# A change to a kernel

A Trainium2 kernel in raw Bass. Each change is traced through the code before it is run; then its result is given, and at the end why.

## The inputs

From the reference program:

~~~python
D_MODEL = 1024
BATCH = 1
SEQ = 256
DEPTH = 2
HEAD_DIM = 64
EPS = 1e-6
A_HEADS = 8
A_PATTERNS = ((128, 1), (512, 4), (2048, 16))
B_Q_HEADS = 8
B_KV_HEADS = 2
B_GROUP = B_Q_HEADS // B_KV_HEADS
B_WINDOW = 128
ATTN_BLOCK = 128
ROPE_THETA = 500000.0
ROT_DIM = HEAD_DIM // 4
C_HEADS = 8
C_KEY_DIM = D_MODEL // C_HEADS
C_VAL_DIM = D_MODEL // C_HEADS
C_CHUNK = 64
D_FF = (7 * D_MODEL) // 2
N_EXPERTS = 8
TOP_K = 2
MOE_BLOCK = 128
N_EVEN = (DEPTH + 1) // 2
N_ODD = DEPTH // 2
A_WIDTH = A_HEADS * HEAD_DIM
B_Q_WIDTH = B_Q_HEADS * HEAD_DIM
B_KV_WIDTH = B_KV_HEADS * HEAD_DIM
IN_ATTN = 3 * A_WIDTH + B_Q_WIDTH + 2 * B_KV_WIDTH
MIX_ATTN = A_WIDTH + B_Q_WIDTH
C_K_WIDTH = C_HEADS * C_KEY_DIM
C_V_WIDTH = C_HEADS * C_VAL_DIM
IN_REC = 2 * C_K_WIDTH + 2 * C_V_WIDTH
kernel_name = "hybrid_dilated_swa_hgrn2_moe"
~~~

The reference program's inputs, by name, type and shape:

~~~text
x: float32 [1, 256, 1024]
positions: int32 [1, 256]
g_mix: float32 [2, 1024]
g_ffn: float32 [2, 1024]
g_final: float32 [1024]
w_in_attn: float32 [1, 1024, 2304]
w_out_attn: float32 [1, 1024, 1024]
attn_sinks: float32 [1, 8]
w_in_rec: float32 [1, 1024, 4096]
rec_lower_bounds: float32 [2, 1024]
rec_norm_g: float32 [1, 1024]
w_out_rec: float32 [1, 1024, 1024]
w_gate_dense: float32 [1, 1024, 3584]
w_up_dense: float32 [1, 1024, 3584]
w_down_dense: float32 [1, 3584, 1024]
w_router: float32 [1, 1024, 8]
w_gate_moe: float32 [1, 8, 1024, 3584]
w_up_moe: float32 [1, 8, 1024, 3584]
w_down_moe: float32 [1, 8, 3584, 1024]
~~~

## The kernel

This version passes the check below. Parts that the changes do not touch are left out, as marked.

~~~python
from contextlib import ExitStack
import numpy as np
import concourse.bass as bass
from concourse import mybir
ALU = mybir.AluOpType
ACT = mybir.ActivationFunctionType
AX = mybir.AxisListType
F32 = mybir.dt.float32
F32R = mybir.dt.float32r
I32 = mybir.dt.int32
U32 = mybir.dt.uint32
U8 = mybir.dt.uint8
P = 128
TT = 2
TOK = P * TT
D = 1024
KC = D // P
# ... lines 18 to 24 left out
FF = 3584
NE = 8
CAP = 128
HALF = CAP // 2
UNIT = 2048
BLK = 512
RAW = 7
SPL = 3
FB = FF // BLK
FCH = FF // P
FFN_UNITS = 4 * FB + FCH // 2
# ... lines 36 to 40 left out
GATE, UP, TR, YB = 0, 2, 4, 6
# ... lines 42 to 51 left out
LAST = ((TR, TR + 1), (GATE, UP))
SMALL_FROM = 5
BEFORE_LOOP = ((0, False), (5, True), (1, False))
LOOP_PLACE = 2
BEHIND_LOOP = ((6, True), (3, False), (7, True), (4, False))
LAST_PLACE = 4
FIRST_BLOCK = (0, 4, 5, 2, 15, 1, 3, 14)
OVER_BLOCK = 6
LAST_BLOCK = FIRST_BLOCK[LAST_PLACE]
# ... lines 61 to 66 stand in the diff
    return 6 * g if g > 1 else 5 * g
OUT_R = ((0, 1), (6, 7))
class Tally:
    def __init__(self):
        self.count, self.per, self.var, self.rounds = {}, {}, None, 0
    def at(self, key, less=0):
        c = self.count.get(key, 0) - less
        p = self.per.get(key, 0)
# ... lines 75 to 78 left out
    def enter(self, var, per):
        self.var, self.per, self.start = var, per, dict(self.count)
    def leave(self, rounds):
        for k in set(self.count) | set(self.per):
            got = self.count.get(k, 0) - self.start.get(k, 0)
            assert got == self.per.get(k, 0), (k, got, self.per.get(k, 0))
# ... lines 85 to 93 left out
def build(nc, x, positions, g_mix, g_ffn, g_final, w_in_attn, w_out_attn, attn_sinks, w_in_rec,
          rec_lower_bounds, rec_norm_g, w_out_rec, w_gate_dense, w_up_dense, w_down_dense,
          w_router, w_gate_moe, w_up_moe, w_down_moe, out):
    ctx = ExitStack()
    with ctx:
# ... lines 99 to 102 left out
        raw = sb("raw", [P, RAW, UNIT])
        w_hi = sb("w_hi", [P, SPL, UNIT], F32R)
        w_lo = sb("w_lo", [P, SPL, UNIT], F32R)
        X = sb("X", [P, TT, D])
        U = sb("U", [P, TT, D])
        t_hi = sb("t_hi", [P, KC, TOK], F32R)
        t_lo = sb("t_lo", [P, KC, TOK], F32R)
# ... lines 110 to 112 left out
        ident = sb("ident", [P, P])
# ... lines 114 to 128 left out
        wr = sb("wr", [P, KC, NE])
# ... lines 130 to 151 left out
        bank = [ctx.enter_context(nc.psum_tensor(f"bank{i}", [P, BLK], F32)) for i in range(8)]
# ... lines 153 to 174 left out
        H = w_at(0, TT * FF).rearrange("p (t f) -> p t f", t=TT)
# ... lines 176 to 215 left out
        unit_done = sem("unit_done")
        full = [sem(f"full{i}") for i in range(8)]
        free = [sem(f"free{i}") for i in range(8)]
# ... lines 219 to 264 left out
        for b in range(FB):
# ... lines 266 to 276 left out
        U0 = len(stream)
        assert FFN_UNITS % RAW == 0 and FFN_UNITS % SPL == 0
        FILLS = {GATE: 4, GATE + 1: 3 + 1, UP: 4, UP + 1: 3 + 1, TR: 4, TR + 1: 3, YB: 1, YB + 1: 1}
        FULLS = {GATE + 1: 1, UP + 1: 1, TR: 4, TR + 1: 3}
        ROUND = dict([(f"fill{b}", c) for b, c in FILLS.items()] + [(f"full{b}", c) for b, c in FULLS.items()],
                     unit=FFN_UNITS)
# ... lines 283 to 288 left out
        def _(sp):
# ... lines 290 to 293 left out
            def load(src, k):
                seen = n.step("unit")
                if k >= RAW:
                    sp.wait_ge(lo_done, n.at("unit", RAW))
# ... lines 298 to 304 left out
                    sp.dma_start(dst[:, 0:2, :], src[:, 0:2, :]).then_inc(head_in, 16)
                    sp.dma_start(dst[:, 2:4, :], src[:, 2:4, :]).then_inc(loaded[0], 16)
                    return
                sp.dma_start(dst, src).then_inc(loaded[k % RAW], 16)
            for k, src in enumerate(stream):
# ... lines 310 to 321 stand in the diff
            def load_phase(e_down, e_next):
                at = U0 + GU
                for pair in range(2 * FB):
                    load_pair(e_next, pair, at)
                    at += 2
                    if pair >= LAG:
                        load(expert_unit(GU + pair - LAG, e_down), at)
                        at += 1
                for j in range(2 * FB - LAG, DOWN):
                    load(expert_unit(GU + j, e_down), at)
                    at += 1
            for pair in range(2 * FB):
                load_pair(0, pair, U0 + 2 * pair)
# ... lines 335 to 341 left out
            with sp.Fori(0, before) as i:
                n.enter(i, {"unit": FFN_UNITS})
                load_phase(sp.value_load(turn_of[0:1, bass.ds(i, 1)], min_val=0, max_val=NE - 1),
                           sp.value_load(turn_of[0:1, bass.ds(i + 1, 1)], min_val=0, max_val=NE - 1))
                n.leave(before)
            e_down = sp.value_load(turn_of[0:1, bass.ds(before, 1)], min_val=0, max_val=NE - 1)
# ... lines 348 to 351 left out
            for j in range(DOWN):
                load(expert_unit(GU + j, e_down), U0 + GU + j)
            ov = out[0].rearrange("(t p) d -> p t d", p=P)
            for t in range(TT):
                for m, ready in ((1, out_done), (0, out_left)):
                    ms = slice(m * BLK, (m + 1) * BLK)
# ... lines 358 to 361 left out
        def _(pool):
            pool.memset(ident[:], 0.0).then_inc(pool_seq, 1)
# ... lines 364 to 368 left out
            pool.affine_select(out=ident[:], in_=ident[:], compare_op=ALU.not_equal, fill=1.0, base=0,
# ... lines 370 to 385 left out
            for q in range(NE):
                pool.memset(tab[:, 0, q:q + 1], float(FIRST_BLOCK[q] * CAP - 1)).then_inc(tab_set, 1)
# ... lines 388 to 392 left out
            pool.memset(tab[:, 2, 0:SMALL_FROM], float(CAP)).then_inc(tab_set, 1)
            pool.memset(tab[:, 2, SMALL_FROM:NE], float(HALF)).then_inc(tab_set, 1)
# ... lines 395 to 405 left out
            pool.wait_ge(unit_done, 20)
            pool.memset(zeros, 0.0).then_inc(zero_set, 1)
            pool.wait_ge(zero_set, 1)
            for r in range(1, 2 * NE):
                pool.dma_start(sent[r * CAP:(r + 1) * CAP, :], zeros).then_inc(zeroed, 16)
            for r in (*range(OVER_BLOCK, OVER_BLOCK + NE), LAST_BLOCK):
                pool.dma_start(done[r * CAP:(r + 1) * CAP, :], zeros).then_inc(zeroed, 16)
            for q in range(SMALL_FROM, NE):
                r = FIRST_BLOCK[q] * CAP + HALF
                pool.dma_start(done[r:r + HALF, :], zeros[0:HALF]).then_inc(zeroed, 16)
            pool.wait_ge(zeroed, 16 * ZEROED)
            pool.dma_start(sent[2 * NE * CAP:, :], zeros).then_inc(y_stored, 16)
# ... lines 418 to 426 left out
            for j in range(4):
                pool.wait_ge(qp_done, j + 1)
                pair = [w[:, j * BLK:(j + 1) * BLK].rearrange("p (n two) -> p n two", two=2) for w in (qT, kT)]
# ... lines 430 to 503 left out
            pool.tensor_copy(gl[:].rearrange("p (t o) -> p t o", o=1),
                             gates[:, :, bass.ds(e_last, 1)]).then_inc(last_done, 1)
# ... lines 506 to 508 left out
            def fetch(lower, upper):
                pool.wait_ge(rows_sent, 16 * 2 * TT)
                pool.dma_start(xrow[0:HALF], sent_h[:, bass.ds(lower, 1), :]).then_inc(row_block, 16)
                pool.dma_start(xrow[HALF:CAP], sent_h[:, bass.ds(upper, 1), :]).then_inc(row_block, 16)
# ... lines 513 to 515 left out
            def store_small(half_block, halves_before):
                pool.dma_start(done_h[:, bass.ds(half_block, 1), :], ybuf[0:HALF]).then_inc(half_stored, 16)
# ... lines 518 to 525 left out
            pool.wait_ge(unit_done, U0 + GU - 1)
# ... lines 527 to 530 left out
            pool.wait_ge(unit_done, rounds_past)
# ... lines 532 to 538 left out
            with pool.Fori(0, before) as i:
                pool.wait_ge(unit_done, i * FFN_UNITS + (rounds_past + FFN_UNITS))
# ... lines 541 to 544 left out
                pool.dma_start(done_v[:, bass.ds(i + FIRST_BLOCK[LOOP_PLACE - 1], 1), :], ybuf).then_inc(y_stored, 16)
            for q in range(4):
                past = rounds_past + FFN_UNITS * (1 + q)
                if q < 3:
                    pool.wait_ge(unit_done, before * FFN_UNITS + past)
                    fetch(ahead_of[q + 1][0] + 1, ahead_of[q + 1][1] + 1)
                results_ready(before + (2 + q))
                if q == 0:
                    pool.dma_start(done_v[:, bass.ds(before + FIRST_BLOCK[LOOP_PLACE - 1], 1), :], ybuf).then_inc(y_stored, 16)
                elif q == 2:
                    pool.dma_start(done_v[:, bass.ds(ahead_of_third + 1, 1), :], ybuf).then_inc(y_stored, 16)
# ... lines 556 to 573 left out
        def _(act):
# ... lines 575 to 578 left out
            def wait_full(b):
                n.step(f"fill{b}")
                act.wait_ge(full[b], n.step(f"full{b}"))
            def wait_units(k, *banks):
                saw_product(*banks)
                act.wait_ge(unit_done, unit_at(k))
# ... lines 585 to 587 left out
            def saw_product(*banks):
                for b in banks:
                    n.step(f"fill{b}")
            def drained(*banks):
                for b in banks:
                    act.wait_ge(free[b], n.at(f"fill{b}"))
# ... lines 594 to 597 left out
            def split_to(k):
                while n.count.get("half", 0) < 2 * k:
                    at = n.count["half"] = n.count.get("half", 0) + 1
                    u, r = (at + 1) // 2, ((at + 1) // 2 - 1) % RAW
                    if at % 2:
                        n.step("unit")
                        n.step(f"loaded{r}", 16)
                        if u > 1:
                            act.wait_ge(loaded[r], n.at(f"loaded{r}"))
                        else:
                            act.wait_ge(head_in, 16)
                        if u > SPL:
                            act.wait_ge(unit_done, n.at("unit", SPL))
                        half = slice(0, UNIT // 2)
                        act.activation(w_hi[:, (u - 1) % SPL, half], raw[:, r, half], ACT.Copy).then_inc(hi_half, 1)
                    else:
                        if u == 1:
                            act.wait_ge(loaded[0], 16)
                        half = slice(UNIT // 2, UNIT)
                        act.activation(w_hi[:, (u - 1) % SPL, half], raw[:, r, half], ACT.Copy).then_inc(hi_done, 1)
# ... lines 618 to 656 left out
            def place(nb, b):
                to, src = proj_place(nb, 0, bank[b])
                act.activation(to, src, ACT.Copy, scale=ss[:, 0, 4:5]).then_inc(free[b], 1)
# ... lines 660 to 680 left out
            for s in range(AH + BH + 3):
                if s == 6:
                    wait_units(9, 3)
                    for t in range(TT):
                        to, src = proj_place(4, t, bank[3][:, t * 256:(t + 1) * 256])
# ... lines 686 to 735 left out
            def ffn_dense(base):
                for b in range(FB):
                    split_to(base + 4 * b + 5)
                    wait_units(base + 4 * b + 2, GATE, GATE + 1)
                    for t in range(TT):
                        act.activation(H[:, t, b * BLK:(b + 1) * BLK], bank[GATE + t][:], ACT.Silu,
                                       scale=ss[:, 1, 4 + t:5 + t]).then_inc(free[GATE + t], 1)
# ... lines 743 to 751 left out
            def hidden_hi(g):
                wait_full(TR + g % 2)
                act.activation(h_hi[:, g % 2, :], bank[TR + g % 2][:], ACT.Copy).then_inc(hh_done, 1)
            def hidden_beside(g):
                wait_full(TR + g % 2)
# ... lines 757 to 765 left out
            for j in range(4):
                saw_product(j)
                drained(j)
                if j == 0:
                    saw_product(6)
# ... lines 771 to 774 left out
            for j in range(4):
                saw_product(4 + j)
                drained(4 + j)
                act.activation(qT[:, j * BLK:(j + 1) * BLK], qT[:, j * BLK:(j + 1) * BLK],
                               ACT.Silu).then_inc(sg_done, 1)
                split_to(min(61 + j, 63) + SPL)
            def evict(nb):
                saw_product(2 * nb % 4, 2 * nb % 4 + 1)
                act.wait_ge(unit_done, 63 + 2 * nb + 2)
                cs = slice(nb % 2 * BLK, (nb % 2 + 1) * BLK)
                for t in range(TT):
                    act.activation((V if nb < 2 else U)[:, t, cs], bank[2 * nb % 4 + t][:],
                                   ACT.Copy if nb < 2 else ACT.Silu,
# ... lines 788 to 798 left out
            for i in range(LEVELS + 1):
                saw_product(level_bank(i, 0), level_bank(i, 1))
# ... lines 801 to 811 left out
            next_stage(3, 24, U0, OUT_R[0] + OUT_R[1])
            saw(0, 1)
            split_to(U0 + AHEAD)
# ... lines 815 to 818 left out
            def gather_hi(rows_t):
                for m, b in enumerate((GATE + 1, UP + 1)):
                    wait_full(b)
                    for c in range(4):
                        k = 4 * m + c
                        act.activation(rows_t[:, k, 0:CAP], bank[b][:, c * P:(c + 1) * P], ACT.Copy,
                                       scale=col[:, 24 + k:25 + k]).then_inc(th_done, 1)
# ... lines 826 to 837 stand in the diff
                act.wait_ge(unit_done, unit_at(to - SPL))
                if small:
                    hidden_beside(g)
                    split_to(to + 2)
                    hidden_hi_small(g)
                else:
                    hidden_hi(g)
            def left_results():
                act.wait_ge(y_stored, n.step("stored", 16))
                wait_units(start + FFN_UNITS, YB, YB + 1)
# ... lines 848 to 862 stand in the diff
                    hidden_hi(1)
                else:
                    split_to(start + behind_pair(2 * FB - 1) + SPL)
                    act.wait_ge(unit_done, unit_at(start + behind_pair(2 * FB - 1)))
                    gather_hi(t_hi)
# ... lines 868 to 875 stand in the diff
                phase(small)
                n.rounds += 1
            act.wait_ge(rounds_in, 1)
            before = act.value_load(nrounds[0:1, 0:1], min_val=1, max_val=NE + 1)
            with act.Fori(0, before) as i:
# ... lines 881 to 885 left out
            for _, small in BEHIND_LOOP[:-1]:
                phase(small, small and n.rounds == 5)
                n.rounds += 1
            hidden_hi(0)
            for g in range(2, 7):
                split_to(start + 2 * (g - 2) + 2 + SPL)
                act.wait_ge(unit_done, unit_at(start + 2 * (g - 2) + 2))
# ... lines 893 to 897 left out
            act.wait_ge(unit_done, unit_at(start + DOWN))
            act.activation(y_hi[1], bank[YB + 1][:].rearrange("p (c n) -> p c n", c=4), ACT.Copy).then_inc(yh_done, 1)
            saw_product(YB, YB + 1)
            def part_square(t, m):
                saw(LAST[t][m])
                drained(LAST[t][m])
                ms = slice(m * BLK, (m + 1) * BLK)
# ... lines 905 to 920 left out
        def _(dve):
# ... lines 922 to 925 left out
            def wait_full(b):
                n.step(f"fill{b}")
                dve.wait_ge(full[b], n.step(f"full{b}"))
            def wait_units(k, *banks):
                saw_product(*banks)
                dve.wait_ge(unit_done, unit_at(k))
# ... lines 932 to 934 left out
            def saw_product(*banks):
                for b in banks:
                    n.step(f"fill{b}")
            def drained(*banks):
                for b in banks:
                    dve.wait_ge(free[b], n.at(f"fill{b}"))
# ... lines 941 to 944 left out
            def split_to(k):
                while n.count.get("half", 0) < 2 * k:
                    at = n.count["half"] = n.count.get("half", 0) + 1
                    u = (at + 1) // 2
                    s, r = (u - 1) % SPL, (u - 1) % RAW
                    if at % 2:
                        dve.wait_ge(hi_half, n.step("unit"))
                        half = slice(0, UNIT // 2)
                        dve.tensor_tensor(w_lo[:, s, half], raw[:, r, half], w_hi[:, s, half].bitcast(F32),
                                          ALU.subtract).then_inc(lo_half, 1)
                    else:
                        dve.wait_ge(hi_done, n.at("unit"))
                        half = slice(UNIT // 2, UNIT)
                        dve.tensor_tensor(w_lo[:, s, half], raw[:, r, half], w_hi[:, s, half].bitcast(F32),
                                          ALU.subtract).then_inc(lo_done, 1)
# ... lines 960 to 985 left out
            dve.wait_ge(full[6], 1)
# ... lines 987 to 989 left out
            dve.wait_ge(full[7], 1)
# ... lines 991 to 1047 left out
            def place(nb, b):
                to, src = proj_place(nb, 1, bank[b])
                dve.tensor_scalar(to, src, ss[:, 0, 5:6], None, ALU.mult).then_inc(free[b], 1)
# ... lines 1051 to 1086 left out
            for s in range(AH + BH + 3):
# ... lines 1088 to 1093 left out
                if s < AH + BH:
                    k, g = s % 3, s >= AH
                    if s >= 3:
                        dve.wait_ge(full[PB], n.at(f"full{PB}"))
# ... lines 1098 to 1146 left out
            def add_halves(nb, banks):
                for c in range(2):
                    for t in range(TT):
                        cs = slice(c * 256, (c + 1) * 256)
                        xb = X[:, t, nb * BLK + c * 256:nb * BLK + (c + 1) * 256]
                        dve.tensor_tensor(xb, xb, bank[banks[t]][:, cs], ALU.add).then_inc(
# ... lines 1153 to 1156 left out
            def hidden_lo(g):
                wait_full(TR + g % 2)
                dve.wait_ge(hh_done, n.step("hh"))
                dve.tensor_tensor(h_lo[:, g % 2, :], bank[TR + g % 2][:], h_hi[:, g % 2, :].bitcast(F32),
                                  ALU.subtract).then_inc(free[TR + g % 2], 1)
            def hidden_sum(g):
                wait_full(TR + g % 2)
# ... lines 1164 to 1166 left out
            def hidden_lo_small(g):
                dve.wait_ge(hh_done, n.step("hh"))
                dve.tensor_tensor(h_pack[:, g % 2, :, 1, :], summed[:, g % 2], h_pack[:, g % 2, :, 0, :].bitcast(F32),
                                  ALU.subtract).then_inc(free[TR + g % 2], 1)
# ... lines 1171 to 1183 left out
            def h_block(b, t, up_bank, gate_bank, rs=None):
                drained(gate_bank)
                hb = H[:, t, b * BLK:(b + 1) * BLK]
                if rs is None:
                    dve.tensor_tensor(hb, hb, bank[up_bank][:], ALU.mult).then_inc(free[up_bank], 1)
                else:
                    dve.scalar_tensor_tensor(hb, bank[up_bank][:], rs, hb, ALU.mult, ALU.mult).then_inc(free[up_bank], 1)
            base = 13
            for b in range(FB):
# ... lines 1193 to 1203 left out
                wait_units(base + 4 * b + 4, UP, UP + 1)
# ... lines 1205 to 1213 left out
            wait_units(base + FFN_UNITS, YB + 1, GATE + 1)
# ... lines 1215 to 1318 left out
            def o_scaled(hf):
                drained(2 * hf, 2 * hf + 1)
                for t in range(TT):
                    f4 = 2 * t + hf
                    for c in range(4):
                        hd = 4 * hf + c
                        uv = U[:, t, hd * P:(hd + 1) * P]
# ... lines 1326 to 1401 left out
            def gather_lo(rows_t):
                for m, b in enumerate((GATE + 1, UP + 1)):
                    wait_full(b)
                    dve.wait_ge(th_done, n.step("th", 4))
                    for c in range(4):
                        k = 4 * m + c
                        ins = dve.scalar_tensor_tensor(
                            rows_t[:, k, CAP:2 * CAP], bank[b][:, c * P:(c + 1) * P], col[:, 24 + k:25 + k],
                            rows_t[:, k, 0:CAP].bitcast(F32), ALU.mult, ALU.subtract)
                    ins.then_inc(free[b], 1)
# ... lines 1412 to 1422 stand in the diff
                if small:
                    hidden_sum(g)
                    split_to(to + 2)
                    hidden_lo_small(g)
                else:
                    hidden_lo(g)
            def right_results():
                dve.wait_ge(y_stored, n.step("stored", 16))
                wait_units(start + FFN_UNITS, YB, YB + 1)
# ... lines 1432 to 1441 stand in the diff
                    hidden_lo(1)
                else:
# ... lines 1444 to 1454 stand in the diff
            dve.wait_ge(rounds_in, 1)
            before = dve.value_load(nrounds[0:1, 0:1], min_val=1, max_val=NE + 1)
            with dve.Fori(0, before) as i:
                n.enter(i, dict(ROUND, th=8, hh=7, stored=16))
                phase(False)
# ... lines 1460 to 1462 left out
            for _, small in BEHIND_LOOP[:-1]:
                phase(small, small and n.rounds == 5)
# ... lines 1465 to 1477 left out
            saw_product(YB, YB + 1)
# ... lines 1479 to 1502 left out
        def _(pe):
            n = Tally()
            def open_bank(b):
                last = n.at(f"fill{b}")
                n.step(f"fill{b}")
                if not (isinstance(last, int) and last == 0):
                    pe.wait_ge(free[b], last)
            def drained(*banks):
                for b in banks:
                    pe.wait_ge(free[b], n.at(f"fill{b}"))
            def unit():
                s = n.count.get("u", 0) % SPL
                n.count["u"] = n.count.get("u", 0) + 1
                pe.wait_ge(lo_half, n.step("unit"))
                return s
            def unit_rest():
                pe.wait_ge(lo_done, n.at("unit"))
            def triple(o, lh, ll, rh, rl, start, stop):
                pe.matmul(o, lh, rh, start=start, stop=False)
                pe.matmul(o, lh, rl, start=False, stop=False)
                return pe.matmul(o, ll, rh, start=False, stop=stop)
            def pair(o, packed, rh, rl, start, stop):
                pe.matmul(o, packed, rh, start=start, stop=False)
                return pe.matmul(o, packed, rl, start=False, stop=stop)
            def transposes(rows_of, halves=((), ()), parts=range(4), early=0):
                for j in parts:
# ... lines 1529 to 1538 left out
                    last.then_inc(full[TB[j]], 1)
            def cols_block(banks, tiles, n_cols=BLK, units=2, fresh=()):
                for b in banks:
                    open_bank(b)
                for h in range(units):
                    if fresh:
                        drained(*fresh[h * len(fresh) // 2:(h + 1) * len(fresh) // 2])
                    col_unit(banks, tiles, h, units, n_cols)
            def col_unit(banks, tiles, h, units, n_cols=BLK):
# ... lines 1548 to 1550 left out
                last.then_inc(unit_done, 1)
            def col_half(banks, t, h, units, s, n_cols=BLK, mixed=False, ks=None):
                per = KC // units
                for k in ks or range(per):
                    if k == per // 2:
                        unit_rest()
                    kk = h * per + k
# ... lines 1558 to 1568 left out
            pe.transpose(bank[6][:, 0:16], rows[0:16, :], ident[0:16, 0:16]).then_inc(full[6], 1)
# ... lines 1570 to 1573 left out
            pe.transpose(bank[7][:, 0:56], rows[:], ident[0:56, 0:56]).then_inc(full[7], 1)
# ... lines 1575 to 1577 left out
            def qk_transposes(j):
# ... lines 1579 to 1584 left out
                last.then_inc(full[QKT[j]], 1)
# ... lines 1586 to 1595 left out
            col_half([4, 5], 1, 1, 2, s).then_inc(unit_done, 1)
            def filler(s):
# ... lines 1598 to 1604 left out
                elif u == 8:
                    if t == 0:
                        open_bank(3)
                    for k in range(KC):
                        if k == KC // 2:
                            unit_rest()
                        ws = slice(k * 256, (k + 1) * 256)
# ... lines 1612 to 1620 left out
                if t == 1 and k1 == 4:
                    last.then_inc(unit_done, 1)
            def scores(h):
# ... lines 1624 to 1631 left out
                pr = slice(half * HD, (half + 1) * HD)
# ... lines 1633 to 1635 left out
                pe.matmul(bank[b][:, P:3 * P], qkT[pr, qc, P:TOK], qkT[pr, kc, :], start=True,
                          stop=True).then_inc(full[b], 1)
            slot = [0]
            for s in range(AH + BH + 3):
# ... lines 1640 to 1654 left out
                if 0 <= s - 2 < AH + BH:
# ... lines 1656 to 1658 left out
                    for m in range(3):
                        last = pe.transpose(bank[PB][:, m * P:(m + 1) * P], sc[:, h % 3, m * P:(m + 1) * P],
                                            ident[:])
                    last.then_inc(full[PB], 1)
# ... lines 1663 to 1674 left out
            s = unit()
            for t in range(TT):
                col_half(OUT_A[0], t, 1, 2, s, ks=range(3))
            drained(VB[1])
            for t in range(TT):
                last = col_half(OUT_A[0], t, 1, 2, s, ks=range(3, 4))
            last.then_inc(unit_done, 1)
            s = unit()
# ... lines 1683 to 1690 stand in the diff
                    for t in range(tiles):
# ... lines 1692 to 1697 stand in the diff
                per = 4 // tiles
                for u in range(per // 2):
                    s = unit()
                    for c in range(2):
                        if c:
                            unit_rest()
                        cc = u * 2 + c
                        for t in range(tiles):
                            for m in range(2):
                                hs = slice((cc * tiles + t) * P, (cc * tiles + t + 1) * P)
                                ws = slice(c * D + m * BLK, c * D + (m + 1) * BLK)
                                fin = g == groups - 1 and cc == per - 1
                                last = triple(bank[ybanks[2 * t + m]][:], h_hi[:, g % 2, hs], h_lo[:, g % 2, hs],
                                              w_hi[:, s, ws], w_lo[:, s, ws], g == 0 and cc == 0, fin)
                    last.then_inc(unit_done, 1)
            def down_unit(j, small=False, into=0):
                g, u = j // 2, j % 2
                hp = (g + into) % 2
                if u == 0:
                    drained(TR + hp)
                s = unit()
                for c in range(2):
                    if c:
                        unit_rest()
                    hs = slice((u * 2 + c) * P, (u * 2 + c + 1) * P)
                    for m in range(2):
                        ws = slice(c * D + m * BLK, c * D + (m + 1) * BLK)
                        first, fin = j == 0 and c == 0, j == DOWN - 1 and c == 1
                        if small:
                            last = pair(bank[YB + m][:], h_hi[:, hp, hs], w_hi[:, s, ws], w_lo[:, s, ws], first, fin)
                        else:
                            last = triple(bank[YB + m][:], h_hi[:, hp, hs], h_lo[:, hp, hs], w_hi[:, s, ws],
                                          w_lo[:, s, ws], first, fin)
                last.then_inc(unit_done, 1)
            def last_down_unit():
                s = unit()
                for m in range(2):
                    for c in range(2):
                        if m < c:
                            unit_rest()
                        hs = slice((2 + c) * P, (3 + c) * P)
                        ws = slice(c * D + m * BLK, c * D + (m + 1) * BLK)
# ... lines 1740 to 1763 stand in the diff
            col_half([GATE, GATE + 1], 1, 0, 2, s)
            transposes(X, OUT_A, parts=(2, 3))
            open_bank(GATE)
            col_half([GATE, GATE + 1], 0, 0, 2, s).then_inc(unit_done, 1)
            drained(TB[2], TB[3])
            col_unit([GATE, GATE + 1], TT, 1, 2)
            for b in range(FB):
                if b:
                    cols_block([GATE, GATE + 1], TT)
                cols_block([UP, UP + 1], TT)
                if b == FB - 2:
                    for g in range(2):
                        hidden_transposes(g, TT)
            for b in (YB, YB + 1, GATE, GATE + 1):
                open_bank(b)
            for g in range(13):
                down_units(g, TT, (YB, YB + 1, GATE, GATE + 1), 14)
                if g + 2 < 14:
                    if g + 2 == 12:
                        drained(UP, UP + 1)
                    hidden_transposes(g + 2, TT)
            x_halves = ((YB, GATE), (YB + 1, GATE + 1))
            drained(TR + 1)
            s = unit()
            for m in range(2):
                for c in range(2):
                    if m < c:
                        unit_rest()
                    for t in range(TT):
                        if m == c == t == 1:
                            transposes(X, x_halves, parts=(0, 1), early=2)
                        hs = slice((c * TT + t) * P, (c * TT + t + 1) * P)
                        ws = slice(c * D + m * BLK, c * D + (m + 1) * BLK)
                        last = triple(bank[x_halves[m][t]][:], h_hi[:, 1, hs], h_lo[:, 1, hs], w_hi[:, s, ws],
                                      w_lo[:, s, ws], False, c == 1)
                last.then_inc((x_half, unit_done)[m], 1)
            for first in (0, 4):
                for j in range(4):
                    if first == 0 and j == 2:
                        pe.wait_ge(row_done, 2)
                        open_bank(7)
                        pe.matmul(bank[7][:, 0:TOK], ones[:], rs_row[:], start=True, stop=True).then_inc(full[7], 1)
                    if first == j == 0:
                        s = unit()
                        for part in range(4):
                            if part == 1:
                                transposes(X, x_halves, parts=(2, 3), early=4)
                            drained(TB[part])
                            if part == 2:
                                unit_rest()
                            if part == 0:
                                open_bank(0)
                                open_bank(6)
                            for c in range(2):
                                for k in (2 * part, 2 * part + 1):
                                    ws = slice(k * 256 + c * P, k * 256 + (c + 1) * P)
                                    last = triple(bank[6 * c][:, 0:TOK], w_hi[:, s, ws], w_lo[:, s, ws],
                                                  t_hi[:, k, :], t_lo[:, k, :], k == 0, k == KC - 1)
                        last.then_inc(unit_done, 1)
                        continue
                    open_bank(first + j)
                    s = unit()
                    for c in range(2):
                        for k in range(KC):
                            if k == KC // 2 and c == 0:
                                unit_rest()
                            ws = slice(k * 256 + c * P, k * 256 + (c + 1) * P)
                            last = triple(bank[first + j][:, c * TOK:(c + 1) * TOK], w_hi[:, s, ws], w_lo[:, s, ws],
                                          t_hi[:, k, :], t_lo[:, k, :], k == 0, k == KC - 1)
                    last.then_inc(unit_done, 1)
# ... lines 1834 to 1864 left out
            def own_products(j):
                pe.wait_ge(qk_done, j + 1)
                open_bank(OWN[j])
                pe.matmul(bank[OWN[j]][:], ones[:], aT[:, j * BLK:(j + 1) * BLK], start=True,
                          stop=True).then_inc(full[OWN[j]], 1)
# ... lines 1870 to 1872 left out
            def outputs(t):
# ... lines 1874 to 1876 left out
                for hf in range(2):
# ... lines 1878 to 1887 left out
                    last.then_inc(full[b], 1)
            own_products(0)
            own_products(1)
            for done in range(1, 33):
# ... lines 1892 to 1899 left out
                if done % 4 == 0:
                    last.then_inc(unit_done, 1)
# ... lines 1902 to 1915 left out
            for nb in range(2):
                for b in OUT_R[nb]:
                    open_bank(b)
                s = unit()
# ... lines 1920 to 1922 left out
                col_half(OUT_R[nb], 1, 0, 2, s).then_inc(unit_done, 1)
            drained(TB[2], TB[3])
            col_unit(OUT_R[0], TT, 1, 2)
            s = unit()
            col_half(OUT_R[1], 0, 1, 2, s)
            transposes(X, OUT_R, parts=(0, 1))
            col_half(OUT_R[1], 1, 1, 2, s).then_inc(unit_done, 1)
            def warm_up(count):
                s = n.count["u"] % SPL
                pe.wait_ge(lo_done, n.at("unit") + 1)
                for j in range(count):
                    pe.matmul(bank[YB][:], t_hi[:, j % 4, 0:P], w_hi[:, s, 0:BLK], start=True, stop=True)
# ... lines 1935 to 1937 left out
            for k in range(KC):
# ... lines 1939 to 1943 left out
                for t in range(TT):
                    for part in (t_hi, t_lo):
                        last = pe.matmul(bank[t][:, 0:2 * NE], part[:, k, t * P:(t + 1) * P], wr16[:, k, :],
                                         start=k == 0 and part is t_hi, stop=k == KC - 1 and part is t_lo)
                    if k == KC - 1:
                        last.then_inc(full[t], 1)
# ... lines 1950 to 1954 left out
            pe.matmul(bank[4][:, 0:2 * NE], ones[:], mk[:, 0:2, :], start=False, stop=True).then_inc(full[4], 1)
            pe.matmul(bank[5][:, 0:NE], ones[:], mk[:, 1, :], start=True, stop=False)
            pe.matmul(bank[5][:, 0:NE], ones[:], mk[:, 2, :], start=False, stop=True).then_inc(full[5], 1)
            warm_up(4)
            def gather():
                pe.wait_ge(s_done, TT)
                for m, b in enumerate((GATE + 1, UP + 1)):
# ... lines 1962 to 1967 left out
                    last.then_inc(full[b], 1)
            def row_transposes():
                pe.wait_ge(row_block, n.step("row", 32))
                for m, b in enumerate((GATE + 1, UP + 1)):
                    open_bank(b)
                    for c in range(4):
                        k = 4 * m + c
                        last = pe.transpose(bank[b][:, c * P:(c + 1) * P], xrow[:, k * P:(k + 1) * P], ident[:])
# ... lines 1976 to 1991 stand in the diff
                        open_bank(TR)
                        for t in range(TT):
                            one_hot = pe.transpose(bank[TR][:, t * P:(t + 1) * P], SL[:, t, :], ident[:])
                        one_hot.then_inc(full[TR], 1)
                    if at == 2 * FB - 1 and not last:
                        row_transposes()
                    if at == LAG:
                        open_bank(YB)
                        open_bank(YB + 1)
                    if at >= LAG:
                        down_unit(at - LAG, small_down)
# ... lines 2003 to 2009 stand in the diff
                block_pair(at, t_hi, False)
                if at == 2 * FB - 2:
                    row_transposes()
            phase(False, True, t_lo)
            phase(True, False, t_hi)
            pe.wait_ge(rounds_in, 1)
            before = pe.value_load(nrounds[0:1, 0:1], min_val=1, max_val=NE + 1)
            with pe.Fori(0, before) as i:
                n.enter(i, {k: c for k, c in dict(ROUND, row=32).items() if k[:4] != "full"})
                phase(False, False, t_hi)
                n.leave(before)
            phase(False, True, t_hi)
# ... lines 2022 to 2034 stand in the diff
                for t in range(TT):
                    open_bank(LAST[t][m])
                    pe.matmul(bank[LAST[t][m]][:].rearrange("p (c n) -> p c n", c=4), ST[:, t * P:(t + 1) * P],
                              y_hi[m], start=True, stop=False)
                drained(YB + m)
                for t in range(TT):
                    pe.matmul(bank[LAST[t][m]][:].rearrange("p (c n) -> p c n", c=4), ST[:, t * P:(t + 1) * P],
                              y_lo[m], start=False, stop=True).then_inc(full[LAST[t][m]], 1)
_INS = ["x", "positions", "g_mix", "g_ffn", "g_final", "w_in_attn", "w_out_attn", "attn_sinks", "w_in_rec",
        "rec_lower_bounds", "rec_norm_g", "w_out_rec", "w_gate_dense", "w_up_dense", "w_down_dense",
        "w_router", "w_gate_moe", "w_up_moe", "w_down_moe"]
# ... lines 2046 to 2061 left out
~~~

## The check

Each version is built for the chip and then run in the instruction-level simulator with its race detector on. The run must end, and the outputs must be finite and agree with the reference within bounds. A version can fail by a data race, a semaphore race, a deadlock, NaN or inf, wrong values, a read of memory that it has not written, or a refusal by the build. The simulator fills memory that was never written with NaN and refuses most reads of bytes that still belong to an earlier tile.

## Change 1, to the kernel above

~~~diff
--- before.py
+++ after.py
@@ -61,6 +61,7 @@
 GU = 4 * FB
 DOWN = FCH // 2
 LAG = 3
+WIDE = 3
 def behind_pair(pair):
     return 2 * (pair + 1) + max(0, pair - LAG)
 def group_at(g):
@@ -310,12 +311,15 @@
                 load(src, k)
             gv = w_gate_moe[0].rearrange("e (k p) f -> p e k f", p=P)
             uv = w_up_moe[0].rearrange("e (k p) f -> p e k f", p=P)
-            dv = w_down_moe[0].rearrange("e (u k p) n -> p e u k n", p=P, k=2)
+            dv = w_down_moe[0].rearrange("e (u p k) n -> p e u k n", p=P, k=2)
             def expert_unit(u, e):
-                if u >= 4 * FB:
-                    return dv[:, bass.ds(e, 1), u - 4 * FB]
-                b, h = u // 4, u % 2
-                return (gv, uv)[u % 4 // 2][:, bass.ds(e, 1), 4 * h:4 * h + 4, b * BLK:(b + 1) * BLK]
+                if u >= GU:
+                    return dv[:, bass.ds(e, 1), u - GU]
+                if u >= 8 * WIDE:
+                    h = u % 2
+                    return (gv, uv)[u % 4 // 2][:, bass.ds(e, 1), 4 * h:4 * h + 4, WIDE * 2 * BLK:]
+                w, h = u // 8, u % 4
+                return (gv, uv)[u % 8 // 4][:, bass.ds(e, 1), 2 * h:2 * h + 2, w * 2 * BLK:(w + 1) * 2 * BLK]
             def load_pair(e, pair, at):
                 for h in range(2):
                     load(expert_unit(2 * pair + h, e), at + h)
@@ -826,12 +830,15 @@
             gather_hi(t_hi)
             assert (n.count[f"fill{YB}"], n.count[f"fill{YB + 1}"]) == Y_FREED
             start = U0 + GU
-            def gate_rows(b, units):
+            def gate_rows(w, units):
+                banks = 2 if w < WIDE else 1
                 split_to(units + SPL)
-                wait_units(units, GATE + b % 2)
-                act.activation(H[:, 0, b * BLK:(b + 1) * BLK], bank[GATE + b % 2][:],
-                               ACT.Silu).then_inc(free[GATE + b % 2], 1)
-                saw_product(UP + b % 2)
+                for m in range(banks):
+                    b = 2 * w + m
+                    wait_units(units, GATE + m)
+                    act.activation(H[:, 0, b * BLK:(b + 1) * BLK], bank[GATE + m][:],
+                                   ACT.Silu).then_inc(free[GATE + m], 1)
+                    saw_product(UP + m)
             def hidden(g, small):
                 to = start + group_at(g) + SPL
                 split_to(to)
@@ -848,15 +855,18 @@
                 act.activation(ybuf[:, 0:BLK], bank[YB][:], ACT.Copy).then_inc(free[YB], 1)
                 n.count["half"] = 2 * (start + AHEAD)
             def phase(small, last=False):
-                for b in range(FB):
-                    if b < 2:
-                        hidden(b, small)
-                    gate_rows(b, start + behind_pair(2 * b))
-                    if last and b == 3:
+                for w in range(WIDE + 1):
+                    if w == 0:
+                        hidden(0, small)
+                        hidden(1, small)
+                    elif w < WIDE:
+                        hidden(2 * w, small)
+                    gate_rows(w, start + behind_pair(4 * w + 1 if w < WIDE else 4 * w))
+                    if w:
+                        hidden(2 * w + 1 if w < WIDE else 2 * w, small)
+                    if last and w == 1:
                         wait_full(TR)
                         act.activation(ST[:], bank[TR][:, 0:TOK], ACT.Copy).then_inc(free[TR], 1)
-                    if b > 1:
-                        hidden(b, small)
                 if last:
                     split_to(start + FFN_UNITS - 2 + SPL)
                     act.wait_ge(unit_done, unit_at(start + FFN_UNITS - 2))
@@ -868,8 +878,9 @@
                 split_to(start + FFN_UNITS + AHEAD)
                 left_results()
             act.activation(epsc[:, 2:3], epsc[:, 0:1], ACT.Silu)
-            for b in range(FB):
-                gate_rows(b, U0 + 4 * b + 2)
+            for w in range(WIDE):
+                gate_rows(w, U0 + 8 * w + 4)
+            gate_rows(WIDE, U0 + 8 * WIDE + 2)
             gather_hi(t_lo)
             split_to(start + AHEAD)
             for _, small in BEFORE_LOOP[:-1]:
@@ -1412,11 +1423,12 @@
             gather_lo(t_hi)
             split_to(U0 + AHEAD)
             start = U0 + GU
-            def up_rows(b, units):
+            def up_rows(w, units):
                 split_to(units + SPL)
-                saw_product(GATE + b % 2)
-                wait_units(units, UP + b % 2)
-                h_block(b, 0, UP + b % 2, GATE + b % 2)
+                for m in range(2 if w < WIDE else 1):
+                    saw_product(GATE + m)
+                    wait_units(units, UP + m)
+                    h_block(2 * w + m, 0, UP + m, GATE + m)
             def hidden(g, small):
                 to = start + group_at(g) + SPL
                 split_to(to)
@@ -1432,10 +1444,11 @@
                 dve.tensor_copy(ybuf[:, BLK:D], bank[YB + 1][:]).then_inc(free[YB + 1], 1)
                 n.count["half"] = 2 * (start + AHEAD)
             def phase(small, last=False):
-                for b in range(FB):
-                    hidden(b, small)
-                    up_rows(b, start + behind_pair(2 * b + 1))
-                    if last and b == 3:
+                for g in range(FB):
+                    hidden(g, small)
+                    if g % 2 or g == FB - 1:
+                        up_rows(g // 2, start + behind_pair(min(2 * g + 1, 2 * FB - 1)))
+                    if last and g == 3:
                         saw(TR)
                 if last:
                     split_to(start + FFN_UNITS - 2 + SPL)
@@ -1444,11 +1457,11 @@
                     gather_lo(t_hi)
                 split_to(start + FFN_UNITS + AHEAD)
                 right_results()
-            for b in range(FB):
-                if b == FB - 1:
-                    split_to(U0 + 4 * b + 2 + SPL)
-                    gather_lo(t_lo)
-                up_rows(b, U0 + 4 * b + 4)
+            for w in range(WIDE):
+                up_rows(w, U0 + 8 * w + 8)
+            split_to(U0 + 8 * WIDE + 2 + SPL)
+            gather_lo(t_lo)
+            up_rows(WIDE, U0 + GU)
             for _, small in BEFORE_LOOP[:-1]:
                 phase(small)
                 n.rounds += 1
@@ -1683,8 +1696,8 @@
             col_half(OUT_A[1], 0, 1, 2, s)
             transposes(X, OUT_A, parts=(0, 1))
             col_half(OUT_A[1], 1, 1, 2, s).then_inc(unit_done, 1)
-            def hidden_transposes(g, tiles, into=0):
-                b = TR + (g + into) % 2
+            def hidden_transposes(g, tiles):
+                b = TR + g % 2
                 open_bank(b)
                 per = 4 // tiles
                 for c in range(per):
@@ -1692,6 +1705,13 @@
                         f0 = (g * per + c) * P
                         last = pe.transpose(bank[b][:, (c * tiles + t) * P:(c * tiles + t + 1) * P],
                                             H[:, t, f0:f0 + P], ident[:])
+                last.then_inc(full[b], 1)
+            def expert_transposes(g, into=0):
+                b = TR + (g + into) % 2
+                open_bank(b)
+                rows_h = H[:, 0, g * BLK:(g + 1) * BLK].rearrange("p (u n k) -> p u k n", u=2, k=2)
+                for c in range(4):
+                    last = pe.transpose(bank[b][:, c * P:(c + 1) * P], rows_h[:, c // 2, c % 2, :], ident[:])
                 last.then_inc(full[b], 1)
             def down_units(g, tiles, ybanks, groups):
                 drained(TR + g % 2)
@@ -1740,24 +1760,21 @@
                         last = triple(bank[YB + m][:], h_hi[:, 1, hs], h_lo[:, 1, hs],
                                       w_hi[:, s, ws], w_lo[:, s, ws], False, c == 1)
                     last.then_inc((y_half, unit_done)[m], 1)
-            def expert_block(b, rows_t, packed=False, fresh=()):
-                open_bank(b)
-                for h in range(2):
-                    if fresh:
-                        drained(fresh[h])
-                    s = unit()
-                    for k in range(KC // 2):
-                        if k == KC // 4:
-                            unit_rest()
-                        kk = h * KC // 2 + k
-                        ws = slice(k * BLK, (k + 1) * BLK)
+            def expert_unit(to, kk, s, rows_t, packed):
+                n_cols = UNIT // len(kk)
+                for k in kk:
+                    at = k - kk[0]
+                    if at == len(kk) // 2:
+                        unit_rest()
+                    for m in range(n_cols // BLK):
+                        ws = slice(at * n_cols + m * BLK, at * n_cols + (m + 1) * BLK)
                         if packed:
-                            last = pair(bank[b][:], rows_t[:, kk, HALF:3 * HALF], w_hi[:, s, ws], w_lo[:, s, ws],
-                                        kk == 0, kk == KC - 1)
+                            last = pair(bank[to + m][:], rows_t[:, k, HALF:3 * HALF], w_hi[:, s, ws], w_lo[:, s, ws],
+                                        k == 0, k == KC - 1)
                         else:
-                            last = triple(bank[b][:], rows_t[:, kk, 0:CAP], rows_t[:, kk, CAP:2 * CAP],
-                                          w_hi[:, s, ws], w_lo[:, s, ws], kk == 0, kk == KC - 1)
-                    last.then_inc(unit_done, 1)
+                            last = triple(bank[to + m][:], rows_t[:, k, 0:CAP], rows_t[:, k, CAP:2 * CAP],
+                                          w_hi[:, s, ws], w_lo[:, s, ws], k == 0, k == KC - 1)
+                last.then_inc(unit_done, 1)
             open_bank(GATE + 1)
             drained(TB[0], TB[1])
             s = unit()
@@ -1976,16 +1993,26 @@
                     last.then_inc(full[b], 1)
             gather()
             def block_pair(at, rows_t, small):
-                b = at // 2
-                if at % 2:
-                    expert_block(UP + b % 2, rows_t, small)
+                if at < 4 * WIDE:
+                    to, packed, part, units, banks = (GATE, UP)[at % 4 // 2], small and at % 4 > 1, at % 2, 4, 2
                 else:
-                    expert_block(GATE + b % 2, rows_t, fresh=(GATE + 1, UP + 1) if b == 0 else ())
+                    to, packed, part, units, banks = (GATE, UP)[at % 2], small and at % 2 == 1, 0, 2, 1
+                if part == 0:
+                    for m in range(banks):
+                        open_bank(to + m)
+                per = KC // units
+                for h in (2 * part, 2 * part + 1):
+                    if at == 0 and h == 0:
+                        drained(GATE + 1)
+                    if at == 1 and h == 2:
+                        drained(UP + 1)
+                    s = unit()
+                    expert_unit(to, range(h * per, (h + 1) * per), s, rows_t, packed)
             def phase(small_down, small_next, rows_t, last=False):
                 before = n.count["u"]
                 for at in range(2 * FB):
-                    if at % 2 == 0:
-                        hidden_transposes(at // 2, 1)
+                    if at % 4 < 2 and at // 4 * 2 + at % 2 < FB:
+                        expert_transposes(at // 4 * 2 + at % 2)
                     block_pair(at, rows_t, small_next)
                     if last and at == 6:
                         pe.wait_ge(last_done, TT)
@@ -2003,7 +2030,7 @@
                 for j in range(2 * FB - LAG, DOWN):
                     if last and j == DOWN - 2:
                         drained(UP)
-                        hidden_transposes(0, 1, into=1)
+                        expert_transposes(0, into=1)
                     down_unit(j, small_down)
                 n.count["u"] = before
             for at in range(2 * FB):
@@ -2022,13 +2049,13 @@
             phase(True, False, t_hi)
             phase(False, True, t_hi)
             phase(True, False, t_hi, last=True)
-            hidden_transposes(1, 1, into=1)
+            expert_transposes(1, into=1)
             open_bank(YB)
             open_bank(YB + 1)
             for j in range(DOWN - 1):
                 down_unit(j, into=1)
                 if j % 2 and j // 2 + 2 < FB:
-                    hidden_transposes(j // 2 + 2, 1, into=1)
+                    expert_transposes(j // 2 + 2, into=1)
             last_down_unit()
             for m in range(2):
                 pe.wait_ge(yh_done, m + 1)
~~~

### Trace

1. Hunks in order.
- `WIDE = 3` is added.
- The down view becomes `"e (u p k) n -> p e u k n"`. `expert_unit` on the SP queue yields `[P,1,2,1024]` slices for u < 24 and `[P,1,4,512]` slices for u in 24..27.
- ACT `gate_rows(w, units)` now drains banks GATE+m into H blocks 2w+m and counts UP+m. ACT `phase` is reordered and the first block's calls are rewritten.
- DVE `up_rows`, `phase` and the first block get the same treatment.
- PE `hidden_transposes` loses `into`. `expert_transposes` reads H with column stride 2 and writes bank TR or TR+1.
- PE `expert_block` is replaced by `expert_unit` plus a new `block_pair`, touching banks 0..3 and `free0..3`.
- The remaining `hidden_transposes(..., into=1)` calls become `expert_transposes`.

2. Loads. GU = 28, DOWN = 14 and FFN_UNITS = 42.
- For u = 0..3, `w, h = u // 8, u % 4` gives w = 0 and gate k rows 0:2, 2:4, 4:6, 6:8, with columns 0:1024. u = 4..7 gives the same for up.
- u = 23 gives w = 2, h = 3, up, columns 2048:3072.
- u = 24, 25 are gate and 26, 27 are up, columns 3072:3584.
- Each slice holds 2048 elements per partition. The wide shape equals that of a down unit, which `load` already handles. The reshaping lines are left out. This closes.

3. Does the down permutation match the transposes? Unit u, partition p, slice k holds weight row 256u + 2p + k. `rows_h` uses `"p (u n k) -> p u k n"`, so chunk c = 2u + k holds columns 256u + 2n + k, landing on partition n. `down_unit` pairs `hs = (u*2+c)*P` with `ws = c*D`. The rows agree. `last_down_unit` pairs `(2+c)*P` with `c*D`, which agrees as well.

4. PE matmul slicing. A wide unit has `len(kk)` = 2 and `n_cols` = 1024. k at position 0 uses columns 0:1024, the half covered by `lo_half`; `unit_rest()` comes at position 1. A narrow unit has 512 columns per k and rests at position 2. Each bank starts at k = 0 and stops at k = 7. Every output is 512 fp32, one bank. No fault here.

5. Tally of fills. In a phase GATE and UP are each opened for w = 0, 1, 2 and the narrow block, making 4. GATE+1 and UP+1 are opened 3 times plus once by `row_transposes`, making 4. That equals `FILLS`. ACT steps GATE+m and UP+m once per m, as does DVE, so the loop assertion on these keys holds.

6. May gate or up rows overwrite H before its transpose? In a phase the transposes 0, 1 come before pairs 0, 1; transposes 2, 3 before pairs 4, 5; and transpose 6 before pair 12. ACT `gate_rows(1)` waits for `behind_pair(5)`, which counts the units of pair 5. Transposes 2 and 3 are issued earlier on PE, and the Trainium skill's TensorE page says matmuls complete in program order. Blocks 2 and 3 have therefore been read. The same holds for w = 0, 2 and 3.

7. Freshness of the row tile. `gather_lo` writes the lo parts of k 0..3 and then increments `free[GATE+1]`; k 4..7 follow under `free[UP+1]`. The old block opened only `bank[GATE]` and called `drained` on GATE+1 and UP+1, whose latest fills were the gather's. The new code is:
`if part == 0: for m in range(banks): open_bank(to + m)`, and then `if at == 0 and h == 0: drained(GATE + 1)`.
Does the open change what `drained` asks for?

8. Follow it by hand. `open_bank(b)` takes `last = n.at(f"fill{b}")`, then `n.step(f"fill{b}")`, and waits for `free[b] >= last`. `drained` waits for `free[b] >= n.at(f"fill{b}")`, the count after any open. The other uses confirm this inclusive meaning: `down_unit` calls `drained(TR + hp)` after the transposes opened that bank, in order to wait for that very fill to be evacuated. Let F be the fills of GATE+1 up to and including the gather.
- `block_pair(0)`: at = 0, to = 0, part = 0, banks = 2. `open_bank(0)` runs. `open_bank(1)` waits for `free[1] >= F`, which `gather_lo` supplies, and the tally becomes F + 1.
- h = 0: `drained(1)` waits for `free[1] >= F + 1`. No unit of this block has been issued.

9. Who supplies increment F + 1? After the gather, the next increment of `free[GATE+1]` is in ACT `gate_rows(0, U0 + 4)`, at m = 1, behind `wait_units(units, GATE + m)`, i.e. `unit_done >= U0 + 4`. `unit_done` is raised by PE only, through `last.then_inc(unit_done, 1)` after each unit. PE stands at the wait before the first of those four units, with `unit_done` at U0. ACT stays at its wait as well. DVE increments `free[GATE+1]` in `gather_lo`, but its next call, `gather_lo(t_lo)`, comes after `up_rows(0, U0 + 8)`, which also waits on units. The cycle is PE → `free[1]` → ACT → `unit_done` → PE.

10. Can anything skip this wait? The guard is `at == 0 and h == 0`, and the prologue loop `for at in range(2 * FB): block_pair(at, ...)` enters with at = 0 and h = 0. `Tally.at` returns the current count with `less=0`. The lines left out in `gather` affect F only; both values shift together. The wait remains one above what can arrive.

11. The second guard, `at == 1 and h == 2: drained(UP + 1)`, precedes pair 2, which is the first to open UP+1. Its count is still the gather's, so that one is sound. Only GATE+1 is opened ahead of its own drain wait.

12. Weighing. Shapes, permutation, tallies and H reuse hold. The GATE+1 wait is met in the first expert block on every schedule, before any wide matmul runs. Nothing printed refuses the build. The forecast is a hang on PE's wait for `free[1]`, with ACT, DVE and then the loads stopping behind it.

Verdict before the run: it deadlocks (chance of passing: 4 in 100).

### Result

The version deadlocked.

~~~text
DeadlockException: Deadlock detected!
simulate(): machine quiescent with 19 timeline(s) still parked — deadlock:
  core 0 I-12667: parked on SemWait { wait: SyncWait { sync_type: semaphore, id: 130, ant_name: Some("free1"), wait_mode: sem_ge_imm, wait_value: Some(25), wait_reg: None }, receive_overhead_ns: 12 }
  core 0 I-219: parked on SemWait { wait: SyncWait { sync_type: semaphore, id: 117, ant_name: Some("lo_done"), wait_mode: sem_ge_imm, wait_value: Some(79), wait_reg: None }, receive_overhead_ns: 0 }
  core 0 I-2443: parked on SemWait { wait: SyncWait { sync_type: semaphore, id: 120, ant_name: Some("unit_done"), wait_mode: sem_ge_imm, wait_value: Some(102), wait_reg: None }, receive_overhead_ns: 8 }
  core 0 I-3408: parked on SemWait { wait: SyncWait { sync_type: semaphore, id: 120, ant_name: Some("unit_done"), wait_mode: sem_ge_imm, wait_value: Some(76), wait_reg: None }, receive_overhead_ns: 8 }
  core 0 I-7036: parked on SemWait { wait: SyncWait { sync_type: semaphore, id: 118, ant_name: Some("hi_half"), wait_mode: sem_ge_imm, wait_value: Some(79), wait_reg: None }, receive_overhead_ns: 7 }
[cut]
~~~

## Trying a fix

Step 8 found it: PE wants `free1` at 25, F + 1; its `open_bank` already waited for F. Drop that guard. The same slip stands in `down_unit`: transposes 3 and 5 open TR+1 before units 2 and 6 drain it; their opens already cover groups 1 and 3.

~~~diff
--- before.py
+++ after.py
@@ -1734,5 +1734,5 @@
                 g, u = j // 2, j % 2
                 hp = (g + into) % 2
-                if u == 0:
+                if u == 0 and (into or g not in (1, 3)):
                     drained(TR + hp)
                 s = unit()
@@ -2003,6 +2003,4 @@
                 per = KC // units
                 for h in (2 * part, 2 * part + 1):
-                    if at == 0 and h == 0:
-                        drained(GATE + 1)
                     if at == 1 and h == 2:
                         drained(UP + 1)
~~~

`open_bank(GATE + 1)` now supplies the row wait before the first unit. In a phase, down units 2 and 6 no longer ask for groups 3 and 5, which ACT evacuates only from 18 and 30 units on; groups 1 and 3 are already waited for at the opens. Tallies and bank fills do not change. Left-out reshaping and waits remain the risk, and the hang hid every later phase, but the printed counts leave a pass likely. Chance of passing: 84 in 100.

The patched version passed the check.

The run confirms that the two hunks together pass; it was not run on a chip. Hunk 2 cures the hang shown. Hunk 1 rests on the count alone, as no run tested it singly. Each dropped drain asked for one fill more than the open before it supplies, but the open supplies every fill that the units behind it need, so the change stays whole. "which ACT evacuates" is loose to the point of false: ACT copies the bank, but DVE's `hidden_lo` or `hidden_lo_small` raises `free[TR + g % 2]`.

## Why change 1 failed

The rule is in the code: `open_bank` waits for every fill before its own, while `drained` counts every opening so far, its own included. The kernel before the change opened only GATE ahead of the wait on GATE+1, so that wait still named the gather's fill.

The second deadlock follows from the same rule, by count and not by a run of its own. At pair 5 `expert_transposes(3)` fills TR+1 before `down_unit(2)` drains it. Freeing that fill needs start + `group_at(3)` = start + 18 units, but only 12 + 2 = 14 are done. Before the change group 3 was transposed at pair 6, behind that drain. Skipping the drain is sound for g = 1 and 3, since opening TR+1 for g + 2 already waited for its evacuation.

A chip would hang at the first wait too, since every further increment of `free1` stands behind units that PE issues only after that wait.

The trace in hindsight. The forecast was right. Step 8 decided it, with step 9 closing the cycle.

Step 9, "ACT stays at its wait", is false where it means `wait_units` at U0 + 4. Pool's 102 is `U0 + GU - 1`, so U0 is 75 and that wait would be for 79; ACT parks earlier, in `split_to`, at `unit_done` >= 76.

Step 11, "Only GATE+1 is opened ahead of its own drain wait", is false: TR+1 is opened for g = 3 at pair 5, before `down_unit(2)` drains it for g = 1, and again for g = 5 at pair 9, before `down_unit(6)`. In step 8, "to wait for that very fill" is false for the same two drains, which ask for the fills of groups 3 and 5. The tally totals of step 5 could not show this. The patched version skips both of those drains.

Step 10 leaned on the unprinted end of `Tally.at`; the message settles that doubt.

To carry over. When a change opens more banks at once or moves transposes earlier, recount each later `drained` on those banks: it demands every fill tallied so far, including one whose release depends on work behind that wait.
